# A change to a kernel

A Trainium2 kernel in Tile. Each change is traced through the code before it is run; then its result is given, and at the end why.

## The inputs

From the reference program:

~~~python
D_MODEL = 1024
BATCH = 1
SEQ = 512
DEPTH = 4
N_MIXERS = 4
EPS = 1e-6
CONV_WIDTH = 1024
CONV_K = 3
FOX_HEADS = 8
FOX_HEAD_DIM = 128
FOX_WIDTH = FOX_HEADS * FOX_HEAD_DIM
Q_BLOCK = 128
GDN_HEADS = 8
GDN_HEAD_DIM = 128
GDN_WIDTH = GDN_HEADS * GDN_HEAD_DIM
GDN_CONV_K = 4
GDN_CHUNK = 64
SWA_HEADS = 16
SWA_KV_HEADS = 4
SWA_GROUP = SWA_HEADS // SWA_KV_HEADS
SWA_HEAD_DIM = 64
SWA_WIDTH = SWA_HEADS * SWA_HEAD_DIM
SWA_KV_WIDTH = SWA_KV_HEADS * SWA_HEAD_DIM
WINDOW = 128
ROPE_THETA = 10000.0
N_CONV_LAYERS = (DEPTH + 3) // 4
N_FOX_LAYERS = (DEPTH + 2) // 4
N_GDN_LAYERS = (DEPTH + 1) // 4
N_SWA_LAYERS = DEPTH // 4
DEPTH_2 = 1
N_MEM = 256
SB_HEADS = 8
SB_HEAD_DIM = 64
SB_WIDTH = SB_HEADS * SB_HEAD_DIM
ML_HEADS = 4
ML_HEAD_DIM = 128
ML_WIDTH = ML_HEADS * ML_HEAD_DIM
ML_CONV = 4
ML_CHUNK = 128
XA_HEADS = 4
XA_HEAD_DIM = 128
XA_WIDTH = XA_HEADS * XA_HEAD_DIM
N_BRANCH = 3
D_FF = 2816
FF_CONV = 3
IN_TOTAL = sum(IN_SIZES)
_drawn_inputs = setup_inputs
def setup_inputs(seed=0):
    out = dict(first_inputs(seed))
    for name, value in second_inputs(seed + 1).items():
        if name != "x":
            out[name + "_2"] = value
    return out
def setup_inputs(seed=0):
    import zlib
    import numpy as np
    out = dict(_drawn_inputs(seed))
    spreads = {}
    factors = {'swa_sinks': 8.0,
     'g_mix_2': 4.313,
     'ml_conv_b_2': 64.0,
     'ml_b_i_2': 200.0,
     'ml_g_out_2': 34.358,
     'g_mem_2': 8.0,
     'xa_g_q_2': 8.0,
     'xa_g_k_2': 8.0,
     'g_ffn_2': 13.55,
     'ff_conv_b_2': 27.482}
    for name, (base, spread) in spreads.items():
        noise = np.random.default_rng([zlib.crc32(name.encode()), seed]).standard_normal(out[name].shape)
        drawn = base * np.exp(spread * noise) if base else spread * noise
        out[name] = __import__('jax').numpy.asarray(drawn.astype(out[name].dtype))
    for name, factor in factors.items():
        out[name] = (out[name] * factor).astype(out[name].dtype)
    return out
~~~

## The kernel

This version passes the check below. Parts that the changes do not touch are left out, as marked.

~~~python
import math
from collections import OrderedDict
from contextlib import ExitStack, contextmanager
import numpy as np
import concourse.bass as bass
from concourse import mybir
F32 = mybir.dt.float32
F32R = mybir.dt.float32r
BF16 = mybir.dt.bfloat16
I32 = mybir.dt.int32
AF = mybir.ActivationFunctionType
ALU = mybir.AluOpType
AX = mybir.AxisListType
PSUM = bass.MemoryType.PSUM
DRAM = bass.MemoryType.DRAM
P = 128
S = 512
D = 1024
NK = 8
NT = 4
EPS = 1e-6
NEG = -1e30
NW = 3
def fm_units(w, order):
    kk, n = w.shape
    u = w.reshape(kk // P, P, n // P, P).transpose(2, 1, 0, 3)
    u = u.reshape(n // P, P, kk)
    return u[np.asarray(order)]
def tm_units(w):
    kk, n = w.shape
    u = w.reshape(kk // 256, 2, P, n // 512, 512).transpose(3, 0, 2, 1, 4)
    return u.reshape(-1, P, 1024)
def small_units(w):
    kk, n = w.shape
    return w.reshape(kk // P, P, n).transpose(1, 0, 2).reshape(P, -1)
def head_rows(v):
    v = np.asarray(v)
    return np.tile(v, P // v.shape[0]).reshape(P, 1)
def cols_of(v):
    return np.asarray(v).reshape(-1, P).T
def rep_of(v):
    v = np.asarray(v).reshape(1, -1)
    return np.broadcast_to(v, (P, v.shape[1]))
def pack(inp):
# ... lines 45 to 85 left out
    outs = [fm_units(g[k][0], range(8)) for k in ("w_sb_out_2", "w_ml_out_2", "w_xa_out_2")]
# ... lines 87 to 130 left out
    inv = 10000.0 ** (-np.arange(32) / 32.0)
    cons = {
        "c": OrderedDict(
            ident=np.eye(P),
            ones=np.ones((P, P)),
            freq=np.tile(inv, (P, 1)),
# ... lines 137 to 167 left out
class Stream:
    def __init__(self, kb, look=NW - 1):
        self.kb, self.look = kb, look
        self.plan, self.ready, self.pos, self.done = [], [], 0, 0
        self.slot, self.unit = 0, None
    def add(self, src, n, base=0):
        for i in range(n):
            self.plan.append(src if n == 1 else src[base + i])
    def fetch(self):
        kb, nc = self.kb, self.kb.nc
        i = self.done
        self.done += 1
        n = self.plan[i].shape[-1]
        raw = kb.wp.tile([P, 1024], F32, tag="raw", name=f"raw{i}", bufs=3)[:, :n]
        nc.sync.dma_start(raw, self.plan[i])
        hi = kb.wp.tile([P, 1024], F32R, tag="whi", name=f"whi{i}", bufs=NW)[:, :n]
        lo = kb.wp.tile([P, 1024], F32R, tag="wlo", name=f"wlo{i}", bufs=NW)[:, :n]
        nc.scalar.copy(hi, raw)
        nc.vector.tensor_sub(lo, raw, hi.bitcast(F32))
        self.ready.append((hi, lo))
    def load(self, i):
        assert i == self.done
        self.done += 1
        n = self.plan[i].shape[-1]
        raw = self.kb.wp.tile([P, 1024], F32, tag="raw", name=f"raw{i}", bufs=3)[:, :n]
        self.kb.nc.sync.dma_start(raw, self.plan[i])
        self.ready.append((raw, None))
    def upper(self, i):
        kb, (raw, _) = self.kb, self.ready[i]
        hi = kb.wp.tile([P, 1024], F32R, tag="whi", name=f"whi{i}", bufs=NW)[:, :raw.shape[1]]
        kb.nc.scalar.copy(hi, raw)
        self.ready[i] = raw, hi
    def lower(self, i):
        kb, (raw, hi) = self.kb, self.ready[i]
        lo = kb.wp.tile([P, 1024], F32R, tag="wlo", name=f"wlo{i}", bufs=NW)[:, :raw.shape[1]]
        kb.nc.vector.tensor_sub(lo, raw, hi.bitcast(F32))
        self.ready[i] = hi, lo
    def take(self):
        r = self.ready[self.pos]
        self.ready[self.pos] = None
        self.pos += 1
        return r
    def tile(self):
        if self.slot % 8 == 0:
            self.unit = self.next()
        c = slice(self.slot % 8 * P, (self.slot % 8 + 1) * P)
        self.slot += 1
        return self.unit[0][:, c], self.unit[1][:, c]
    def next(self):
        while self.done < min(self.pos + 1 + self.look, len(self.plan)):
            self.fetch()
        r = self.ready[self.pos]
        self.ready[self.pos] = None
        self.pos += 1
        return r
class Weave:
    LATENCY = {"PE": 0.25, "ACT": 0.15, "DVE": 0.12, "POOL": 0.2}
    def __init__(self, **banks):
        self.now = 0.0
        self.free_at = dict.fromkeys(self.LATENCY, 0.0)
        self.banks = {k: [0.0] * n for k, n in banks.items()}
        self.at, self.val = {}, {}
        self.chains = []
        self.busy = dict.fromkeys(self.LATENCY, 0.0)
    def begin(self, chain, rank=1, filler=False):
        c = [self.now, chain, None, rank, filler]
        self.chains.append(c)
        self.resume(c)
    def resume(self, c):
        self.now = c[0]
        c[2] = next(c[1], None)
        if c[2] is None:
            self.chains.remove(c)
    def put(self, key, val=True):
        self.at[key], self.val[key] = self.now, val
    def release(self, bank):
        self.banks[bank].append(self.now)
    def start(self, c):
        what = c[2]
        if what[0] == "until":
            return max([c[0]] + [self.at.get(k, math.inf) for k in what[1:]])
        if what[0] == "sleep":
            return c[0]
        if what[0] == "take":
            return max(c[0], min(self.banks[what[1]], default=math.inf))
        t = max(c[0], self.free_at[what[0]])
        if len(what) > 2:
            t = max(t, min(self.banks[what[2]], default=math.inf))
        return t + 0.35 if c[4] else t
    def run(self):
        while self.chains:
            c = min(self.chains, key=lambda c: (self.start(c) if c[2][0] in ("until", "sleep", "take") else max(self.start(c), self.free_at[c[2][0]]), c[3]))
            t = self.start(c)
            assert t < math.inf, [(c[2], c[0]) for c in self.chains]
            what = c[2]
            if what[0] == "until":
                c[0] = t
            elif what[0] == "sleep":
                c[0] = t + what[1]
            elif what[0] == "take":
                self.banks[what[1]].remove(min(self.banks[what[1]]))
                c[0] = t
            else:
                t -= 0.35 if c[4] else 0.0
                if len(what) > 2:
                    self.banks[what[2]].remove(min(self.banks[what[2]]))
                end = t + what[1]
                self.free_at[what[0]] = end
                self.busy[what[0]] += what[1]
                c[0] = end + (0.0 if c[4] else self.LATENCY[what[0]])
            self.resume(c)
class KB:
    def __init__(self, ctx, tc, aps, off, coff):
        self.ctx, self.tc, self.nc, self.aps = ctx, tc, tc.nc, aps
        self.off, self.coff = off, coff
        pool = lambda *a, **k: ctx.enter_context(tc.tile_pool(*a, **k))
        self.cp = pool(name="cp", bufs=1)
        self.wp = pool(name="wp", bufs=4)
        self.ap = pool(name="ap", bufs=1)
        self.gs = pool(name="gs", bufs=2)
        self.pj = pool(name="pj", bufs=3, space=PSUM)
        self.uid = 0
        self.lp = self.sp = self.pa = self.stage = None
        self.stage = ("pa", 4)
        nc = self.nc
        a = aps["cols"]
        self.cols = self.cp.tile([P, a.shape[1]], F32, name="cols")
        nc.scalar.dma_start(self.cols, a)
        self.cons = {}
        self.load_cons("c", self.cp)
        self.ident = self.con("ident")
        self.ones = self.con("ones")
        self.nhalf = self.cp.tile([P, 16], F32, name="nhalf")
        nc.gpsimd.memset(self.nhalf, -0.5)
        self.W = Stream(self)
        self.dp = pool(name="dp", bufs=1, space=DRAM)
        self.identb = self.cp.tile([P, P], BF16, name="identb")
        nc.vector.tensor_copy(self.identb, self.ident)
    def load_cons(self, grp, pool):
        a = self.aps[grp]
        t = pool.tile([P, -(-a.shape[1] // 16) * 16], F32, name=f"cons_{grp}")[:, :a.shape[1]]
        self.nc.gpsimd.dma_start(t, a)
        self.cons[grp] = t
    def col(self, key, j=None):
        o, n = self.off[key]
        return self.cols[:, o:o + n] if j is None else self.cols[:, o + j:o + j + 1]
    def con(self, key):
        grp, o, n = self.coff[key]
        return self.cons[grp][:, o:o + n]
    def n(self, s):
        self.uid += 1
        return f"{s}{self.uid}"
    @contextmanager
    def scope(self, cons=None, banks=5):
        old = self.lp, self.sp, self.pa, self.stage
        with ExitStack() as c:
            self.stage = ("pa", banks)
            if banks:
                self.pa = c.enter_context(self.tc.tile_pool(name=self.n("pa"), bufs=banks, space=PSUM))
            self.lp = c.enter_context(self.tc.tile_pool(name=self.n("lp"), bufs=2))
            self.sp = c.enter_context(self.tc.tile_pool(name=self.n("sp"), bufs=4))
            if cons:
                self.load_cons(cons, self.lp)
            yield
        self.lp, self.sp, self.pa, self.stage = old
    def big(self, name, dt=F32, bufs=2, shape=None):
        shape = list(shape or [P, S])
        if len(shape) > 2 or shape[1] % 16 == 0:
            return self.lp.tile(shape, dt, tag=name, name=self.n(name), bufs=bufs)
        n = shape[1]
        return self.lp.tile([shape[0], -(-n // 16) * 16], dt, tag=name, name=self.n(name), bufs=bufs)[:, :n]
    def glob(self, name, dt=F32, bufs=1):
        return self.ap.tile([P, S], dt, tag=name, name=self.n(name), bufs=bufs)
    def small(self, shape, name, bufs=4, dt=F32):
        return self.sp.tile(shape, dt, tag=name, name=self.n(name), bufs=bufs)
    def acc(self, name="pj"):
        return self.pj.tile([P, S], F32, tag="pj", name=self.n(name))
    def att(self, name="pa"):
        tag, bufs = self.stage
        return self.pa.tile([P, S], F32, tag=tag, name=self.n(name), bufs=bufs)
    def mm3(self, out, a, b, start, stop):
        nc = self.nc
        (ah, al), (bh, bl) = a, b
        nc.tensor.matmul(out, ah, bh, start=start, stop=False)
        nc.tensor.matmul(out, ah, bl, start=False, stop=False)
        self.last = nc.tensor.matmul(out, al, bh, start=False, stop=stop)
    def split(self, src, name, scale=None, bufs=8, new=None):
        nc = self.nc
        new = new or self.big
        hi = new(name + "h", F32R, bufs)
        lo = new(name + "l", F32R, bufs)
        if scale is None:
            nc.scalar.copy(hi, src)
            nc.vector.tensor_sub(lo, src, hi.bitcast(F32))
        else:
            nc.scalar.activation(hi, src, AF.Copy, scale=scale)
            nc.vector.scalar_tensor_tensor(lo, src, scale, hi.bitcast(F32), ALU.mult, ALU.subtract)
        return hi, lo
    def fm(self, h, nk=NK):
        wh, wl = self.W.next()
        ps = self.acc()
        for k in range(nk):
            c = slice(k * P, (k + 1) * P)
            self.mm3(ps, (wh[:, c], wl[:, c]), h[k], k == 0, k == nk - 1)
        return ps
    def fm_tiles(self, h):
        ps = self.acc()
        for k in range(len(h)):
            self.mm3(ps, self.W.tile(), h[k], k == 0, k == len(h) - 1)
        return ps
    def tm(self, h, nt=NT):
        ps = [self.acc() for _ in range(min(nt, 3))]
# ... lines 380 to 390 left out
    def norm_begin(self):
        self.h, self.sq = [], None
    def norm_chunk(self, x, gain):
        nc = self.nc
        self.h.append(self.split(x, "h", gain, new=self.glob))
        if self.sq is None:
            self.sq = s = self.glob("sqa")
        else:
            s = self.glob("sq")
        nc.scalar.activation(s, x, AF.Square)
        if s is self.sq:
            pass
        else:
            nc.vector.tensor_add(self.sq, self.sq, s)
    def rstd_col(self, sq, n, scale=None, nt=NT):
        nc = self.nc
        ps = self.att("ms")
        for t in range(nt):
            nc.tensor.matmul(ps[:, t:t + 1], sq[:, t * P:(t + 1) * P], self.ones[:, 0:1], start=True, stop=True)
        m = self.gs.tile([P, NT], F32, tag="ms", name=self.n("ms"))
# ... lines 411 to 416 left out
        rc = self.gs.tile([P, 16], F32, tag="rcol", name=self.n("rcol"), bufs=3)[:, :NT]
        nc.gpsimd.tensor_tensor(rc[:, :nt], m[:, :nt], self.nhalf[:, :nt], ALU.pow)
        return rc
    def col_bcast(self, rc, name):
        nc = self.nc
        dg = self.glob("sq")
        for t in range(NT):
            nc.vector.tensor_scalar_mul(dg[:, t * P:(t + 1) * P], self.ident, rc[:, t:t + 1])
        ps = self.att("bc")
        nc.tensor.matmul(ps, self.ones, dg, start=True, stop=True)
        b = self.glob(name)
        nc.scalar.copy(b, ps)
        return b
    def norm_end(self):
        self.rc = self.rstd_col(self.sq, D)
        self.rb = self.col_bcast(self.rc, "rb")
    def silu_z(self, bufs=3):
        nc = self.nc
        zps = self.fm(self.h)
        z = self.big("z", bufs=bufs)
        nc.vector.tensor_mul(z, zps, self.rb)
        nc.scalar.activation(z, z, AF.Silu)
        return z
    def silu_z_tanh(self, bufs=3):
        nc = self.nc
        zps = self.fm(self.h)
        z = self.big("z", bufs=bufs)
        nc.vector.scalar_tensor_tensor(z, zps, 0.5, self.rb, ALU.mult, ALU.mult)
        t = self.big("zt", bufs=2)
        nc.scalar.activation(t, z, AF.Tanh)
        nc.vector.scalar_tensor_tensor(z, t, 1.0, z, ALU.add, ALU.mult)
        return z
    def gate(self, y, z, col=None):
        nc = self.nc
        gg = self.big("gg", bufs=1)
        if col is None:
            nc.vector.tensor_mul(gg, y, z)
        else:
            nc.vector.scalar_tensor_tensor(gg, y, col, z, ALU.mult, ALU.mult)
        return self.split(gg, "g")
    def load_x(self, k):
        x = self.glob("x", bufs=3)
        self.nc.sync.dma_start(x, self.x[k])
        return x
    def out_proj(self, g, gain, scale=None):
        nc = self.nc
        self.norm_begin()
        new = [None] * NK
        for m in range(NK):
            x = self.load_x(m)
            if scale is not None:
                nc.vector.scalar_tensor_tensor(x, x, self.col("nwf", m), scale, ALU.mult, ALU.mult)
            ps = self.fm_tiles(g)
            nc.vector.tensor_add(x, ps, x)
            if gain is None:
                nc.sync.dma_start(self.aps["out"][m], x)
                continue
            new[m] = self.dp.tile([P, S], F32, name=self.n("xd"), tag="xd", bufs=16)
            nc.sync.dma_start(new[m], x)
            if gain == "nwf":
                self.norm_chunk_final(x, m)
            else:
                self.norm_chunk(x, self.col(gain, m))
        self.x = new
    def conv_layer(self):
# ... lines 482 to 507 left out
    def bcast_rows(self, rows, n, name):
        nc = self.nc
        d = self.dp.tile([n, S], F32, name=self.n(name))
        nc.gpsimd.dma_start(d, rows)
        def get(r, bufs=2):
            b = self.big(name, bufs=bufs)
            nc.sync.dma_start(b, d[r:r + 1, :].to_broadcast([P, S]))
            return b
        return get
    def small_fm(self, n, h):
        hi, lo = self.W.next()
        ps = self.acc()
        for k in range(NK):
            c = slice(k * n, (k + 1) * n)
            self.mm3(ps[:n, :], (hi[:, c], lo[:, c]), h[k], k == 0, k == NK - 1)
        return ps
    def fox_layer(self):
# ... lines 525 to 527 left out
        H = 8
# ... lines 529 to 533 left out
        def values(half):
            ps = self.tm(h)
            for t in range(NT):
                v[half][t] = self.big("v", bufs=8)
                nc.scalar.activation(v[half][t], ps[t], AF.Copy, scale=rc[:, t:t + 1])
# ... lines 539 to 549 left out
        for hd in range(H):
# ... lines 551 to 595 left out
    def neg_log_sigmoid(self, x, n):
        nc = self.nc
        a = self.big("la", bufs=1)
        nc.scalar.activation(a[:n], x[:n], AF.Abs)
        nc.scalar.preload_act_table_set("natural_log_exp_and_others")
        nc.scalar.activation(a[:n], a[:n], AF.Exp, scale=-1.0)
        nc.scalar.activation(a[:n], a[:n], AF.Ln, bias=1.0)
        nc.vector.tensor_scalar_min(x[:n], x[:n], 0.0)
        nc.vector.tensor_sub(a[:n], a[:n], x[:n])
        return a
    def conv_taps(self, u, key, j, n, name="y", bias=None, bufs=2):
        nc = self.nc
        y = self.big(name, bufs=bufs)
        if bias is None:
            nc.vector.tensor_scalar_mul(y, u[:, 0:S], self.col(f"{key}0", j))
        else:
            nc.vector.tensor_scalar(y, u[:, 0:S], self.col(f"{key}0", j), bias, ALU.mult, ALU.add)
        for t in range(1, n):
            nc.vector.scalar_tensor_tensor(y, u[:, t:t + S], self.col(f"{key}{t}", j), y, ALU.mult, ALU.add)
        return y
    def t4(self, src, name, dst=None):
        ps = self.att(name)
        for t in range(NT):
            c = slice(t * P, (t + 1) * P)
            self.nc.tensor.transpose(ps[:, c], src[:, c], self.ident)
        return ps
    def sumsq4(self, ps, name, tmp="sqs"):
        nc = self.nc
        s = self.big(tmp, bufs=1)
        nc.scalar.activation(s, ps, AF.Square)
        r = self.small([P, NT], name)
        nc.vector.tensor_reduce(r, s.rearrange("p (t d) -> p t d", t=NT), AX.X, ALU.add)
        return r
    def rsqrt_small(self, r, scale, eps, name, n=NT):
        nc = self.nc
        m = self.small([P, n], name + "m")
        nc.vector.tensor_scalar(m, r, scale, eps, ALU.mult, ALU.add)
        o = self.small([P, n], name)
        nc.gpsimd.tensor_tensor(o, m, self.nhalf[:, :n], ALU.pow)
        return o
    def gdn_layer(self):
        nc = self.nc
        h, W = self.h, self.W
        H, NZ = 8, 2
        blk = [slice(t * P, (t + 1) * P) for t in range(NT)]
        v4 = lambda a: a.rearrange("p (t d) -> p t d", t=NT)
        strict = self.con("strict").unsqueeze(1).to_broadcast([P, NT, P])
        causT = self.con("causT").unsqueeze(1).to_broadcast([P, NT, P])
        us = [self.big(f"u{i}", bufs=1, shape=[P, S + 3]) for i in range(2)]
        for u in us:
            nc.gpsimd.memset(u[:, 0:3], 0.0)
        wv = self.weave = Weave(pj=3, pa=2, pb=1, po=1, pc=1, inv=1, w=NW - (W.done - W.pos), raw=3, u=2, z=2, heads=2, y0=3, y1=3, y2=3, d=3)
        g = [None] * H
        uq = list(us)
        def bank(tag, bufs, name):
            self.stage = (tag, bufs)
            return self.att(name)
        def t4(src, tag, bufs, name):
            self.stage = (tag, bufs)
            return self.t4(src, name)
        def norm():
            yield "sleep", 1.5
            yield "PE", 0.95, "pa"
            ps = bank("pa", 2, "ms")
            for t in range(NT):
                nc.tensor.matmul(ps[:, t:t + 1], self.sq[:, blk[t]], self.ones[:, 0:1], start=True, stop=True)
            yield "DVE", 0.15
            m = self.gs.tile([P, NT], F32, tag="ms", name=self.n("ms"))
# ... lines 664 to 666 left out
            rc = self.gs.tile([P, 16], F32, tag="rcol", name=self.n("rcol"), bufs=3)[:, :NT]
# ... lines 668 to 679 left out
            wv.release("pa")
            wv.put("rb")
        def rates(bps):
            yield "until", "rb"
            yield "DVE", 0.7
            rows = self.big("E", shape=[40, S])
            xb = self.big("E")
            nc.vector.tensor_mul(xb[:40], bps[:40], self.rb[:40])
            wv.release("pj")
            nc.gpsimd.memset(rows, 0.0)
            A = slice(32, 40)
            nc.vector.tensor_scalar_add(xb[A], xb[A], self.col("gdt")[A])
            yield "ACT", 5.5
            nc.scalar.activation(rows[:8], xb[:8], AF.Tanh, scale=0.5)
            la, lb = self.big("Gb", bufs=3), xb
            nc.scalar.activation(la[A], xb[A], AF.Abs)
# ... lines 696 to 699 left out
            nc.scalar.activation(ea[A], self.col("gal")[A], AF.Exp)
            yield "DVE", 4.0
            nc.vector.tensor_scalar(rows[:8], rows[:8], 0.5, 0.5, ALU.mult, ALU.add)
            nc.vector.tensor_scalar_max(lb[A], xb[A], 0.0)
# ... lines 704 to 707 left out
            self.Gb = self.bcast_rows(rows[A], H, "Gb")
            wv.put("Gb")
            yield "PE", 0.35, "pa"
            gps = bank("pa", 2, "gc")
            for t in range(NT):
                nc.tensor.transpose(gps[:, t * 40:(t + 1) * 40], rows[:, blk[t]], self.ident[:40, :40])
            yield "DVE", 0.7
            gc = self.small([P, NT, 40], "cols", 1)
            nc.vector.tensor_copy(gc, gps[:, :NT * 40].rearrange("p (t c) -> p t c", t=NT))
            wv.release("pa")
            ng = self.small([P, NT, H], "ng", 1)
            nc.vector.tensor_scalar_mul(ng, gc[:, :, 32:40], -1.0)
            nb = self.small([P, NT, H], "nb", 1)
            nc.vector.tensor_scalar_mul(nb, gc[:, :, 0:8], -1.0)
            yield "ACT", 0.2
            nbe = self.small([P, NT, H], "nbe", 1)
            nc.scalar.activation(nbe, gc[:, :, 32:40], AF.Exp)
            yield "DVE", 0.15
            nc.vector.tensor_mul(nbe, nbe, nb)
            wv.put("rates", (gc, ng, nb, nbe))
        def conv_silu(ps, i, hd):
            yield "until", "rb"
            yield "take", f"y{i}"
            yield "DVE", 0.65, "u"
            u = uq.pop(0)
            nc.vector.tensor_mul(u[:, 3:], ps, self.rb)
            wv.release("pj")
            key = "gw"
            j = i * 8 + hd
            y = self.big(f"y{i}", bufs=3)
            yield "DVE", 0.5
            nc.vector.tensor_scalar_mul(y, u[:, 0:S], self.col(f"{key}0", j))
            for t in range(1, 4):
                yield "DVE", 0.76
                nc.vector.scalar_tensor_tensor(y, u[:, t:t + S], self.col(f"{key}{t}", j), y, ALU.mult, ALU.add)
            yield "ACT", 0.6
            nc.scalar.activation(y, y, AF.Silu)
            return y, u
        def give(u):
            uq.append(u)
            wv.release("u")
        def keys(ps, hd):
            kT, u = yield from conv_silu(ps, 1, hd)
            sq = u[:, 3:]
            yield "take", "heads"
            yield "PE", 0.5, "pa"
            kps = t4(kT, "pa", 2, "kt")
            ssk = self.small([P, NT], "ssk", 2)
# ... lines 756 to 776 left out
            wv.release("pa")
            wv.put(("k", hd), knT)
            yield "until", ("d", hd), "rates"
            gc, ng, nb, nbe = wv.val["rates"]
            dc, dT, kd, eg, G = wv.val["d", hd]
            yield "PE", 0.95, "pa"
            kk = bank("pa", 2, "kk")
            for t in range(NT):
                nc.tensor.matmul(kk[:, blk[t]], knT[:, blk[t]], knT[:, blk[t]], start=True, stop=True)
            yield "DVE", 1.1
            for t in range(NT):
                nc.vector.scalar_tensor_tensor(dc[:, blk[t]], kk[:, blk[t]], nb[:, t, hd:hd + 1], dc[:, blk[t]], ALU.mult, ALU.mult)
            wv.release("pa")
            yield "take", "inv"
            X = yield from self.block_inverses(dc)
            yield "ACT", 0.9
            for t in range(NT - 1):
                nc.scalar.activation(kn[:, blk[t]], kn[:, blk[t]], AF.Copy, scale=kd[:, t:t + 1])
            E = yield from self.unit_inverse_T(dc, X)
            wv.release("inv")
            yield "until", ("v", hd), ("q", hd)
            bv = wv.val["v", hd]
            At, qd, e2 = wv.val["q", hd]
            yield "take", "po"
            ops = bank("po", 1, "o")
            so = self.small([P, NT], "sso", 2)
            Sx = None
            for t in range(NT):
# ... lines 805 to 807 left out
                else:
                    yield "PE", 0.25, "pc"
                    ks = bank("pc", 1, "ks")
                    nc.tensor.matmul(ks[:, :P], knT[:, c], Sx, start=True, stop=True)
# ... lines 812 to 827 left out
                if t > 0:
                    nc.tensor.matmul(ops[:, c], qd[:, c], Sx, start=True, stop=False)
                nc.tensor.matmul(ops[:, c], At[:, c], vn, start=t == 0, stop=True)
                if t < NT - 1:
                    Sn = self.small([P, P], "S", 2)
# ... lines 833 to 835 left out
                    else:
                        yield "DVE", 0.3
                        nc.vector.scalar_tensor_tensor(Sn, Sx, eg[:, t:t + 1], ds_ps[:, :P], ALU.mult, ALU.add)
                    wv.release("pc")
                    Sx = Sn
                wv.begin(squares(ops, so, c, t), 2)
            yield "sleep", 0.5
            yield "DVE", 0.1
            m = self.small([P, NT], "rom", 2)
            nc.vector.scalar_tensor_tensor(m, so, 1.0 / P, e2, ALU.mult, ALU.add)
            yield "POOL", 1.2
            ro = self.small([P, NT], "ro", 2)
# ... lines 848 to 850 left out
            for t in range(NT):
                nc.scalar.activation(on[:, blk[t]], ops[:, blk[t]], AF.Copy, scale=ro[:, t:t + 1])
            wv.release("po")
            for b in ("heads", "d", "y0", "y1", "y2"):
                wv.release(b)
            yield "PE", 0.5, "pc"
# ... lines 857 to 868 left out
        def gated(y, z, hd, col=None):
            yield "DVE", 0.7
            gg = self.big("gg", bufs=1)
            if col is None:
# ... lines 873 to 877 left out
            nc.scalar.copy(hi, gg)
            yield "DVE", 0.65
            nc.vector.tensor_sub(lo, gg, hi.bitcast(F32))
            g[hd] = hi, lo
        def squares(ops, so, c, t):
            yield "ACT", 0.4
            jk = self.small([P, P], "jk", 1)
            nc.scalar.activation(jk, ops[:, c], AF.Square, accum_out=so[:, t:t + 1])
        def decays(hd):
            yield "until", "rates"
            yield "take", "d"
            gc, ng, nb, nbe = wv.val["rates"]
            G = self.Gb(hd, 3)
            dc, dT = self.big("dc", bufs=3), self.big("dT", bufs=3)
            yield "sleep", 2.5
            yield "POOL", 1.3
            nc.gpsimd.tensor_sub(v4(dc), strict, v4(G))
            yield "POOL", 1.3
            nc.gpsimd.tensor_add(v4(dT), causT, v4(G))
            yield "DVE", 0.1
            kd = self.small([P, NT], "kd")
            nc.vector.tensor_add(kd, v4(G)[:, :, P - 1], ng[:, :, hd])
            yield "ACT", 3.4
            nc.scalar.activation(kd, kd, AF.Exp)
            for t in range(NT):
                nc.scalar.activation(dc[:, blk[t]], dc[:, blk[t]], AF.Exp, bias=gc[:, t, 32 + hd:33 + hd])
                nc.scalar.activation(dT[:, blk[t]], dT[:, blk[t]], AF.Exp, bias=ng[:, t, hd:hd + 1])
            nc.scalar.activation(G, G, AF.Exp)
            yield "POOL", 0.4
            eg = self.small([P, NT], "eg")
            nc.gpsimd.tensor_copy(eg, v4(G)[:, :, P - 1])
            wv.put(("d", hd), (dc, dT, kd, eg, G))
        def values(ps, hd):
            vT, u = yield from conv_silu(ps, 2, hd)
            give(u)
            yield "until", "rates"
            gc = wv.val["rates"][0]
            yield "PE", 0.5, "pa"
            vps = t4(vT, "pa", 2, "vt")
            yield "ACT", 1.2
            for t in range(NT):
                nc.scalar.activation(vT[:, blk[t]], vps[:, blk[t]], AF.Copy, scale=gc[:, t, hd:hd + 1])
            wv.release("pa")
            wv.put(("v", hd), vT)
        def queries(ps, hd):
# ... lines 923 to 947 left out
            nc.gpsimd.tensor_mul(qT, qT, G)
            wv.put(("q", hd), (At, qT, e2))
        def gates(ps, hd):
            yield "until", "rb"
            yield "take", "z"
            yield "DVE", 0.65
            z = self.big("z", bufs=2)
            nc.vector.tensor_mul(z, ps, self.rb)
            wv.release("pj")
            yield "ACT", 0.6
            nc.scalar.activation(z, z, AF.Silu)
            wv.put(("z", hd), z)
            if hd >= H - NZ:
                yield "until", ("o", hd)
                yield from gated(wv.val["o", hd], z, hd)
                wv.release("z")
        todo = [(f, hd) for hd in range(H) for f in ((keys, values, queries, gates) if hd < H - NZ else (keys, values, queries))]
        todo += [(gates, hd) for hd in range(H - NZ, H)]
        first = W.pos
        def weights():
            for i in range(W.done, first + len(todo) + 1 + 2):
                yield "take", "raw"
                W.load(i)
                wv.begin(halves(i), 1)
        def halves(i):
            yield "sleep", 4.0
            n = W.plan[i].shape[-1] / 1024
            yield "ACT", 0.1 + 0.9 * n, "w"
            W.upper(i)
            yield "DVE", 0.1 + 1.06 * n
            W.lower(i)
            wv.release("raw")
            wv.put(("w", i))
        def projections():
            for n, (f, hd) in enumerate([(rates, None)] + todo):
                i = first + n
                if i >= loaded:
                    yield "until", ("w", i)
                wh, wl = W.take()
                m = 40 if f is rates else P
                yield "take", "pj"
                ps = self.acc()
                for k in range(NK):
                    yield "PE", 0.70
                    c = slice(k * m, (k + 1) * m)
                    self.mm3(ps[:m, :], (wh[:, c], wl[:, c]), h[k], k == 0, k == NK - 1)
                wv.release("w")
                if f is rates:
                    wv.begin(rates(ps), 0)
                else:
                    if f is keys:
                        wv.begin(decays(hd), 2)
                    wv.begin(f(ps, hd), 1)
        loaded = W.done
        E = mybir.EngineType
        with self.tc.manual_schedule(engines={E.PE, E.Activation, E.DVE, E.Pool, E.SP}):
            wv.begin(weights(), 1)
            wv.begin(norm(), 0)
            wv.begin(projections(), 3, True)
            wv.run()
        print("weave: gdn", round(wv.now, 1), {k: round(v, 1) for k, v in wv.busy.items()})
        self.stage = ("pa", 2)
        self.out_proj(g, "nw3")
    def block_inverses(self, N):
        nc = self.nc
        B = 16
        v4 = lambda a: a.rearrange("p (t d) -> p t d", t=NT)
        yield "ACT", 1.0
        d1 = self.small([P, NT, 2, B], "d1", 1)
        for r in range(4):
            c = slice(32 * r, 32 * r + 32)
            nc.scalar.copy(d1[c].rearrange("p t a b -> p t (a b)"), v4(N)[c, :, c])
        yield "DVE", 0.4
        half = self.con("half").rearrange("p (a b) -> p a b", a=2).unsqueeze(1).to_broadcast([P, NT, 2, B])
        nc.vector.tensor_mul(d1, d1, half)
        d2 = self.small([P, NT, B], "d2", 2)
        nc.vector.tensor_add(d2, d1[:, :, 0], d1[:, :, 1])
        dd = self.dp.tile([P, NT * B], F32, name=self.n("dd"), tag="dd", bufs=2)
        nc.sync.dma_start(dd, d2.rearrange("p t b -> p (t b)"))
        lb = self.small([P, B, NT, B], "lb", 1)
        src = dd.rearrange("(b i) f -> b (i f)", i=B).unsqueeze(1).to_broadcast([P // B, B, B * NT * B])
        nc.sync.dma_start(lb.rearrange("p i t j -> p (i t j)"), src)
        yield "POOL", 0.4
        X = self.small([P, NT, B], "X", 2)
        nc.gpsimd.tensor_copy(X, self.con("e16").unsqueeze(1).to_broadcast([P, NT, B]))
        tmp = self.small([P, NT, B], "tmp", 2)
        yield "sleep", 5.0
        for j in range(B - 1):
            yield "DVE", 0.47
            n = B - 1 - j
            for a in (slice(0, 2), slice(2, 4)):
                nc.vector.tensor_mul(tmp[:, a, :n], lb[:, j + 1:, a, j].rearrange("p i t -> p t i"), X[:, a, j:j + 1].to_broadcast([P, 2, n]))
            for a in (slice(0, 2), slice(2, 4)):
                nc.vector.tensor_add(X[:, a, j + 1:], X[:, a, j + 1:], tmp[:, a, :n])
        return X
    def unit_inverse_T(self, N, X):
        nc, wv = self.nc, self.weave
        v4 = lambda a: a.rearrange("p (t d) -> p t d", t=NT)
        def bank(name):
            self.stage = ("pb", 1)
            return self.att(name)
        yield "POOL", 1.1
        off = self.small([P, S], "off", 1)
        nc.gpsimd.tensor_mul(v4(off), v4(N), self.con("off16").unsqueeze(1).to_broadcast([P, NT, P]))
        for s in (16, 32, 64):
# ... lines 1053 to 1113 left out
            X = X2
        return X.rearrange("p t c -> p (t c)")
    def rope_tables(self):
        nc = self.nc
        with ExitStack() as c:
            tp = c.enter_context(self.tc.tile_pool(name="rope", bufs=1))
            pi = tp.tile([P, NT], I32, name="pos_i")
            nc.gpsimd.dma_start(pi, self.aps["pos"])
            pf = tp.tile([P, NT], F32, name="pos_f")
            nc.vector.tensor_copy(pf, pi)
            ang = tp.tile([P, NT, 32], F32, name="ang")
# ... lines 1125 to 1129 left out
            for name, quarter in (("sin", 0.0), ("cos", 0.25)):
                k = tp.tile([P, NT, 32], F32, name=f"k_{name}")
                r = self.cp.tile([P, NT, 32], F32, name=f"rope_{name}")
# ... lines 1133 to 1143 left out
    def swa_layer(self):
# ... lines 1145 to 1154 left out
        nc.vector.tensor_scalar_mul(sr[:, :, :32], sr[:, :, 32:], -1.0)
        def rope(ps, t, n, outs):
            p3 = ps.rearrange("p (n d) -> p n d", n=n)
            a, b = self.big("ra", F32, 1, [P, n, 64]), self.big("rb", F32, 1, [P, n, 64])
            bc = lambda v: v.unsqueeze(1).to_broadcast([P, n, v.shape[1]])
            nc.vector.tensor_mul(a, p3, bc(cr[:, t]))
            nc.vector.tensor_mul(b[:, :, :32], p3[:, :, 32:], bc(sr[:, t, :32]))
            nc.vector.tensor_mul(b[:, :, 32:], p3[:, :, :32], bc(sr[:, t, 32:]))
            for o in outs:
                nc.vector.tensor_add(o, a, b)
        vt, kt = [], []
        ps = self.tm(h)
# ... lines 1167 to 1267 left out
    def norm_chunk_final(self, x, m):
        nc = self.nc
        if m == 0:
            self.gg = self.cp.tile([P, 32], F32, name="gg_mix")[:, :NK]
# ... lines 1272 to 1275 left out
        nc.scalar.activation(s, x, AF.Square, scale=self.col("nwf", m))
# ... lines 1277 to 1281 left out
    def norm_end_final(self):
        nc = self.nc
        r1 = self.rstd_col(self.sq, D)
        r2 = self.rstd_col(self.sq2, D, r1)
        rc = self.gs.tile([P, 16], F32, tag="rcol", name=self.n("rcol"), bufs=3)[:, :NT]
        nc.vector.tensor_mul(rc, r1, r2)
        self.rc = rc
        self.rb = self.col_bcast(rc, "rb")
        self.rb1 = self.col_bcast(r1, "sqb")
    def mem_split(self, pool):
        nc = self.nc
        hi, lo = pool.tile([P, NK, 256], F32R, name="mem_hi"), pool.tile([P, NK, 256], F32R, name="mem_lo")
        self.mem_sq = ss = pool.tile([P, 256], F32, name="mem_sq")
# ... lines 1295 to 1334 left out
    def xa_heads(self):
        nc = self.nc
        out = []
        with self.scope():
            for hd in range(4):
# ... lines 1340 to 1381 left out
                y = self.yp.tile([P, S], F32, tag="y", name=self.n("y"), bufs=12)
# ... lines 1383 to 1385 left out
    def ml_heads(self):
# ... lines 1387 to 1389 left out
        H = 4
        with self.scope():
            self.stage = ("s", 3)
            ps = self.small_fm(36, h)
            A, F = slice(0, 4), slice(32, 36)
# ... lines 1395 to 1410 left out
            M = self.big("M", bufs=1, shape=[4, S])
# ... lines 1412 to 1438 left out
            for hd in range(H):
# ... lines 1440 to 1497 left out
                y = self.yp.tile([P, S], F32, tag="y", name=self.n("y"), bufs=12)
# ... lines 1499 to 1501 left out
    def sb_heads(self):
# ... lines 1503 to 1505 left out
        with self.scope():
# ... lines 1507 to 1520 left out
            for p in range(4):
# ... lines 1522 to 1526 left out
                ops = self.pa.tile([P, S], F32, tag="o", name=self.n("o"), bufs=1)
                sps = [None] * NT
                for b in reversed(range(NT)):
                    w = S - b * P
                    z2 = self.pa.tile([P, 2, S], F32, tag="z", name=self.n("z"), bufs=2)
# ... lines 1532 to 1565 left out
                y = self.yp.tile([P, S], F32, tag="y", name=self.n("y"), bufs=12)
# ... lines 1567 to 1569 left out
    def mix_layer(self):
        nc = self.nc
        with self.scope("c4", banks=0):
# ... lines 1573 to 1580 left out
            with self.scope(banks=0):
                ysp = [[self.split(y, f"y{i}", bufs=4) for y in yy] for i, yy in enumerate(ys)]
                mg = []
                for m in range(0, NK, 2):
# ... lines 1585 to 1592 left out
                    acc = [self.yp.tile([P, S], F32, tag="y", name=self.n("acc"), bufs=12) for _ in range(2)]
# ... lines 1594 to 1626 left out
def build(tc, aps, off, coff, layers=range(6)):
    with ExitStack() as ctx:
        kb = KB(ctx, tc, aps, off, coff)
        nc = tc.nc
        W = kb.W
# ... lines 1632 to 1648 left out
        for i in range(4):
            if i in layers:
                if i == 3:
                    kb.mp = ctx.enter_context(tc.tile_pool(name="mp", bufs=1))
# ... lines 1653 to 1656 left out
        if 4 in layers:
            if 3 not in layers:
                kb.mp = ctx.enter_context(tc.tile_pool(name="mp", bufs=1))
# ... lines 1660 to 1667 left out
def kernel(**inputs):
# ... lines 1669 to 1674 left out
    for k, v in arrays.items():
        aps[k] = nc.dram_tensor(f"in_{k}_dram", v.shape, mybir.dt.from_np(v.dtype), kind="ExternalInput").ap()
    aps["out"] = nc.dram_tensor("out_0_dram", (NK, P, S), F32, kind="ExternalOutput").ap()
# ... lines 1678 to 1683 left out
~~~

## The check

Each version is built for the chip and then run in the instruction-level simulator with its race detector on. The run must end, and the outputs must be finite and agree with the reference within bounds. A version can fail by a data race, a semaphore race, a deadlock, NaN or inf, wrong values, a read of memory that it has not written, or a refusal by the build. The simulator fills memory that was never written with NaN and refuses most reads of bytes that still belong to an earlier tile. Tile gives a tile its slot at its first write; tiles of one tag take their slots in the order in which the code first writes them, while other ready work may be reordered; a deadlock over slots is found when the kernel is built. The race detector takes semaphore waits and drains, with what follows from them, as order. Queue order serves between TensorE's matmuls and transposes, except in the row-tile case below; on another engine it does not order a compute instruction's write after an earlier compute instruction's read, whatever the distance. It also counts as data races, when nothing orders them, two engines on one PSUM bank and 32-partition quadrant, reads included; two matmuls from different row tiles of one tiling mode into one bank and quadrant; and two Pool instructions in which different Q7 cores both read or both write the same 16 partitions, the cores being counted from each operand's start partition. A wait on an engine's compute instruction covers its earlier compute instructions. Most reads of SBUF or PSUM bytes last written under another tensor's name are refused, padding included.

## Change 1, to the kernel above

~~~diff
--- before.py
+++ after.py
@@ -644,7 +644,7 @@
         us = [self.big(f"u{i}", bufs=1, shape=[P, S + 3]) for i in range(2)]
         for u in us:
             nc.gpsimd.memset(u[:, 0:3], 0.0)
-        wv = self.weave = Weave(pj=3, pa=2, pb=1, po=1, pc=1, inv=1, w=NW - (W.done - W.pos), raw=3, u=2, z=2, heads=2, y0=3, y1=3, y2=3, d=3)
+        wv = self.weave = Weave(pj=3, pa=2, pb=1, po=1, pc=1, bi=1, ui=1, w=NW - (W.done - W.pos), raw=3, u=2, z=2, heads=3, y0=3, y1=3, y2=3, d=3)
         g = [None] * H
         uq = list(us)
         def bank(tag, bufs, name):
@@ -787,13 +787,15 @@
             for t in range(NT):
                 nc.vector.scalar_tensor_tensor(dc[:, blk[t]], kk[:, blk[t]], nb[:, t, hd:hd + 1], dc[:, blk[t]], ALU.mult, ALU.mult)
             wv.release("pa")
-            yield "take", "inv"
+            yield "take", "bi"
             X = yield from self.block_inverses(dc)
+            wv.release("bi")
+            yield "take", "ui"
             yield "ACT", 0.9
             for t in range(NT - 1):
                 nc.scalar.activation(kn[:, blk[t]], kn[:, blk[t]], AF.Copy, scale=kd[:, t:t + 1])
             E = yield from self.unit_inverse_T(dc, X)
-            wv.release("inv")
+            wv.release("ui")
             yield "until", ("v", hd), ("q", hd)
             bv = wv.val["v", hd]
             At, qd, e2 = wv.val["q", hd]
~~~

### Trace

1. Hunks.
 - Hunk 1: the `Weave` token counts. `inv=1` becomes `bi=1, ui=1`, and `heads` goes from 2 to 3. These are Python scheduling tokens. No tile, shape or `bufs` value changes.
 - Hunk 2: in `keys`, `bi` is held around `block_inverses` and released, and `ui` is then held around the `kn` scaling and `unit_inverse_T`. The tags touched are d1, d2, dd, lb, X, tmp, off, pb, and everything guarded by `heads`.

2. What the tokens do. `Weave.run` picks which chain emits next, inside `manual_schedule(engines={E.PE, E.Activation, E.DVE, E.Pool, E.SP})`. The name and the engine set indicate that emission order becomes queue order. Tile still places the semaphores. If a tile's first write is emitted while every slot of its tag is held by tiles whose last reader comes later, the write waits for the slot. That closes into a cycle when the later reader depends on something queued behind the waiting write. The test is therefore live tiles per tag against `bufs`. Instructions and operands are unchanged, so legality and space are unchanged.

3. Does the Weave starve itself (`assert t < math.inf`)? `bi` is released unconditionally after `block_inverses`. `ui` is released after `unit_inverse_T`. The order is always heads, bi, ui, po. A chain waiting on `ui` holds no `bi`. No token cycle forms.

4. Tags inside `block_inverses`, under `bi=1`.
 - `d1` (1 slot) has its last read at `tensor_add(d2, ...)`.
 - `lb` (1 slot) and `tmp` (2 slots) have their last reads in the j loop, which ends at j=14.
 - `d2` (2 slots) and `dd` are read by the DMAs of the same call.
 All of these reads are emitted before `wv.release("bi")`, so the next head's writes follow them.

5. Tag `X`: `self.small([P, NT, B], "X", 2)` outlives `bi` and is read in `unit_inverse_T`. Before the change, one `inv` token covered both phases, so at most one block result was pending. Now take heads 0, 1 and 2, which `heads=3` admits together:
 - Head 0 writes X0, releases bi and takes ui.
 - Head 1 writes X1 and runs 15 DVE steps of 0.47 plus a sleep of 5.0, about 15 units. It releases bi and waits on ui.
 - Head 2 can take bi and write X2, a third tile for two slots, unless the reads of X0 have already been emitted.
 The tail of `unit_inverse_T` shows `X = X2` and returns `X.rearrange(...)` as `E`. `E` lives past `release("ui")` into the t loop. Whether `X2` shares the tag "X" is in the left-out lines of `unit_inverse_T`. If it does, head 1's early Pool write takes the slot that head 0's next level needs. This suspicion stays open.

6. `heads` 2 to 3. The token is taken in `keys` shortly before `ssk = self.small([P, NT], "ssk", 2)`. It is released only after the `on` copies: `for b in ("heads", "d", "y0", "y1", "y2")`. The other tokens in that release match slot counts exactly:
 - y0, y1, y2 = 3 against `self.big(f"y{i}", bufs=3)`
 - d = 3 against `dc`, `dT` and `Gb` with 3 slots
 - z = 2 against `bufs=2`
 By that pattern, `heads=2` guards tiles with two slots that live for the whole head. `self.big` defaults to `bufs=2`. `knT` is read at `matmul(ks[:, :P], knT[:, c], Sx, ...)` up to t=3. `kn` is scaled after the block inverse. `At` and `e2` from `queries` are read in the t loop and at `rom`. The lines that set them are left out of `keys` and `queries`, so their slot counts cannot be read there.

7. Is a third head actually admitted? Projections cost 8 × 0.70 = 5.6 units each, so a head's projections cost 17 to 22 units of PE. A head's chain has the conv (about 4), the norms, about 15 in the block inverse, three doubling levels, and four serial t steps. That spans several projection periods. With y=3 and d=3, head 2 reaches `take "heads"` while head 0 is still in its inverse. Before the change it waited there. Now it passes and emits its first writes ahead of head 0's remaining PE, ACT and DVE work.

8. The consequence. If any per-head tile of step 6 has two slots, head 2's write waits for head 0's release. Head 0's last readers need instructions on the same in-order engine, queued behind that write: the ACT `kn` scaling, DVE `Sn`, and the PE matmuls. That is a cycle over slots, found at build. No stale read or race results, because Tile waits for releases.

9. PSUM. The pa, pb, po and pc tokens are unchanged. `pb` is used under `ui=1`, just as it was under `inv=1`. `po` is still single. There is no new bank pressure: 3+2+1+1+1 = 8 banks.

10. Weighing. Races, NaN, wrong values and space are closed by steps 2, 4 and 9. The printed lines show two tokens loosened with no `bufs` raised. Three pending X tiles become possible against 2 slots, and a third head is admitted into a region whose token was 2 where the sibling tokens equal their slot counts. The cycle is not proven, since the lines that set `kn`, `knT`, `At` and `X2` are left out. A slot deadlock is the expected first failure. A pass needs those tags to have room.

Verdict before the run: it deadlocks (chance of passing: 27 in 100).

### Result

The version read memory that it had not written, or went out of bounds.

~~~text
RuntimeError: Attempt to read data for sbuf tensor sso1054_6949 (id: 1045) accessed memory that's potentially conflicting with
  - sso882_5948 (line 342, 
~~~

## Trying a fix

The message says a read of `sso1054` met bytes still belonging to `sso882`; the cut-off line 342 belongs to `sso882`. `so` has four columns, written by separate `squares` chains through `accum_out=so[:, t:t+1]`. After t=3, `keys` only sleeps 0.5 and then emits the read of all of `so` into `m`. The last square needs "ACT", which one `decays` booking alone can hold for 3.4, so the read can be emitted before the write it needs, and Tile then sees no dependency on it. `heads=3` and the split `bi`/`ui` tokens moved the ACT bookings and likely exposed this. The repair must tie the read to the emission of all four squares: each chain puts a key and `keys` waits for the four. This also keeps squares of `ops` ahead of `wv.release("po")`.

~~~diff
--- before.py
+++ after.py
@@ -841,6 +841,6 @@
                     wv.release("pc")
                     Sx = Sn
-                wv.begin(squares(ops, so, c, t), 2)
-            yield "sleep", 0.5
+                wv.begin(squares(ops, so, c, t, hd), 2)
+            yield "until", ("sq", hd, 0), ("sq", hd, 1), ("sq", hd, 2), ("sq", hd, 3)
             yield "DVE", 0.1
             m = self.small([P, NT], "rom", 2)
@@ -882,8 +882,9 @@
             nc.vector.tensor_sub(lo, gg, hi.bitcast(F32))
             g[hd] = hi, lo
-        def squares(ops, so, c, t):
+        def squares(ops, so, c, t, hd):
             yield "ACT", 0.4
             jk = self.small([P, P], "jk", 1)
             nc.scalar.activation(jk, ops[:, c], AF.Square, accum_out=so[:, t:t + 1])
+            wv.put(("sq", hd, t))
         def decays(hd):
             yield "until", "rates"
~~~

Every write of `so` is now emitted before `m` reads it, so Tile can order the read behind all four. `squares` takes no token, so the new wait cannot starve the Weave. No tile or byte is added. The failing version already got through the build with three heads, which speaks against a slot cycle, but the emission order shifts and two-slot tags such as X could still close one. A pass is likely. Chance of passing: 84 in 100.

The patched version passed the check.

The run bears out that the read of `so` had been emitted before a write by a `squares` chain; it was not run on a chip. The patch cures the fault: all four writes of `so` are emitted before its read. It gives up only the fixed `yield "sleep", 0.5` and keeps `heads=3`, `bi` and `ui`. Which ACT booking delayed a square stays unproven. That the change exposed the gap is shown: the kernel above passes the check, and only the lines of change 1 differ.

## Why change 1 failed

The deciding rule is that Tile derives dependencies from emission order: a read emitted before its writer gets no wait on that writer. The reader and the `squares` chains stand unchanged in the original kernel, where only the modelled timing of `Weave` kept them in order. By the code a chip would be harmed too (not run): `m` and `ro` would use a stale sum of squares.

The trace in hindsight. No step visited `squares` or `yield "sleep", 0.5`. Step 2 narrowed the search: "The test is therefore live tiles per tag against `bufs`". It assumed that a new emission order can only cause slot waits. Step 8 then claimed "No stale read or race results, because Tile waits for releases". Releases protect slot reuse, not a read emitted before its writer. Step 10 repeated that closure. The printed code showed the gap: `squares` has no `wv.put` and the reader has no `until`, while step 7 already reckoned with a third head emitting work ahead of head 0's remaining ACT work.

The slot deadlock that step 5 suspected and that steps 8 and 10 and the verdict expected did not occur: the version built and ran until the refused read. The patched version passed with `heads=3`, `bi`, `ui` and every slot count unchanged.

Smaller slips: step 6 lists z in the release tuple, where it is absent. In step 5, 15 × 0.47 + 5.0 is 12.05, and about 16 with the other steps and latencies.

To carry over. When a change to `Weave` tokens or timings alters emission order, list every value passed between chains and check that a `put`/`until` pair, a token, or a `wv.begin` of the reading chain after the write orders writer before reader. A `sleep` holds only for the schedule it was tuned on.
